# A change to a kernel

A Trainium2 kernel in raw Bass. Each change is traced through the code before it is run; then its result is given, and at the end why.

## The inputs

From the reference program:

~~~python
D_MODEL = 1024
BATCH = 1
SEQ = 256
DEPTH = 1
DEC_BATCH = 1
DEC_SEQ = 2048
PAST_LEN = 128
GRID_W = 64
EPS = 1e-6
N_HEADS = 8
N_KV_HEADS = 2
HEAD_DIM = 64
D_ATTN = N_HEADS * HEAD_DIM
D_KV = N_KV_HEADS * HEAD_DIM
Q_BLOCK = 128
ROPE_THETA = 10000.0
SSM_HEADS = 8
SSM_HEAD_DIM = 64
D_SSM = SSM_HEADS * SSM_HEAD_DIM
SSM_STATE = 64
SSM_GROUPS = 2
CONV_K = 5
CHUNK = 128
D_XBC = D_SSM + 2 * SSM_GROUPS * SSM_STATE
D_MIX = D_ATTN + D_SSM
D_IN_PROJ = D_ATTN + 2 * D_KV + D_SSM + D_XBC + 2 * SSM_HEADS
N_EGROUPS = 4
EXPERTS_PER_GROUP = 8
N_EXPERTS = N_EGROUPS * EXPERTS_PER_GROUP
TOP_K = 2
D_EXPERT = 512
MOE_BLOCK = 128
N_MOD = 6
kernel_name = "hymba_axial_gqa_bissd_hmoe_encoder"
~~~

The reference program's inputs, by name, type and shape:

~~~text
x_prompt: float32 [1, 256, 1024]
x_sample: float32 [1, 2048, 1024]
c_prompt: float32 [1, 1024]
c_sample: float32 [1, 1024]
w_ada: float32 [1, 1024, 6144]
b_ada: float32 [1, 6144]
norm1_g: float32 [1, 1024]
w_in: float32 [1, 1024, 2064]
q_norm_g: float32 [1, 64]
k_norm_g: float32 [1, 64]
attn_out_g: float32 [1, 512]
conv_w: float32 [1, 5, 1, 768]
conv_b: float32 [1, 768]
a_log: float32 [1, 2, 8]
dt_bias: float32 [1, 2, 8]
d_skip: float32 [1, 8]
ssm_norm_g: float32 [1, 512]
w_out: float32 [1, 1024, 1024]
norm2_g: float32 [1, 1024]
w_rg: float32 [1, 1024, 4]
b_rg: float32 [1, 4]
w_re: float32 [1, 4, 1024, 8]
b_re: float32 [1, 4, 8]
w1: float32 [1, 32, 1024, 512]
w3: float32 [1, 32, 1024, 512]
w2: float32 [1, 32, 512, 1024]
final_g: float32 [1024]
~~~

## The kernel

This version passes the check below. Parts that the changes do not touch are left out, as marked.

~~~python
import math
from contextlib import ExitStack
import numpy as np
import concourse.bass as bass
from concourse import mybir
F32 = mybir.dt.float32
I32 = mybir.dt.int32
F32R = mybir.dt.float32r
ALU = mybir.AluOpType
ACT = mybir.ActivationFunctionType
AX = mybir.AxisListType
P = 128
D = 1024
KC = D // P
# ... lines 15 to 18 left out
ST = 256
NST = T // ST
HD = 64
NH, NKV = 8, 2
NQK = NH + NKV
GRID_W = 64
THETA = 10000.0
SSM_H, SSM_G, SSM_N = 8, 2, 64
D_SSM = 512
D_XBC = D_SSM + 2 * SSM_G * SSM_N
XC = D_XBC // P
TAPS = 5
# ... lines 31 to 36 stand in the diff
NE = NG * EG
# ... lines 38 to 44 stand in the diff
def wait_alone(eng, sem, value, passed):
    if isinstance(value, int):
        wait(eng, sem, value)
    else:
        eng.wait_ge(sem, value)
        eng.sem_inc(passed, 1)
class Tally:
    def __init__(self, eng, sem):
        self.eng, self.sem, self.base, self.n = eng, sem, 0, 0
    def done(self, instruction):
        instruction.then_inc(self.sem, 1)
        self.n += 1
    def link(self, instruction):
        self.done(instruction)
        self.eng.wait_ge(self.sem, self.base + self.n)
    def here(self):
        return self.base + self.n
    def at(self, base):
# ... lines 63 to 68 stand in the diff
        def sb(name, shape, dt=F32):
            return ctx.enter_context(nc.sbuf_tensor(name, shape, dt))
# ... lines 71 to 92 stand in the diff
            for src in ("c_prompt", "c_sample", "norm1_g", "norm2_g", "conv_w", "conv_b", "attn_out_g", "ssm_norm_g"):
                n = math.prod(I[src].shape) // P
                flat = I[src]
# ... lines 96 to 98 left out
                sp.dma_start(rows[at:at + n, :], flat.rearrange("(r p) -> r p", p=P)).then_inc(rows_in, 16)
# ... lines 100 to 114 stand in the diff
            gp.memset(S["empty_slots"][:, :, 0], 0).then_inc(zeroed, 1)
            gp.memset(S["empty_slots"][:, :, 1], 2 * T).then_inc(zeroed, 1)
            gp.wait_ge(zeroed, 3)
            gp.memset(S["kT1"][HD:HD + 1, :, :].bitcast(F32), 1.0).then_inc(zeroed, 1)
            gp.wait_ge(zeroed, 4)
            gp.dma_start(R["row_ids"].rearrange("(p b) o -> p b o", p=P), S["empty_slots"][:, :, :]).then_inc(zero_out, 16)
# ... lines 121 to 173 stand in the diff
        for u in range(2):
# ... lines 175 to 177 left out
def input_phase(nc, I, S, R):
    ctx = ExitStack()
    with ctx:
        def sb(name, shape, dt=F32):
# ... lines 182 to 191 stand in the diff
        qr = sb("qk_rotated", [P, 2, NQK * HD])
        hst = sb("head_stat", [P, 2, 3, NQK])
        rope = sb("rope_tables", [P, S_SAMPLE // P, 2, HD // 2])
        gain = sb("qk_gain", [P, NQK, HD])
# ... lines 196 to 201 left out
        ps_x = ctx.enter_context(nc.psum_tensor("ps_x", [P, KC, P], F32))
        ps_q = ctx.enter_context(nc.psum_tensor("ps_qT", [P, NH, P], F32))
# ... lines 204 to 213 stand in the diff
        q_turned, k_turned, q_staged, k_kept = sem("q_turned"), sem("k_turned"), sem("q_staged"), sem("k_kept")
        conv_ready, tail_ready = sem("conv_ready"), sem("tail_ready")
        act_own, dve_own = sem("act_own"), sem("dve_own")
        block = ctx.enter_context(nc.Block())
        conv_rows = R["conv"].rearrange("(c p) t -> p c t", p=P)
# ... lines 219 to 230 stand in the diff
                sp.dma_start(gain[:, h0:h0 + n, :], src).then_inc(consts_in, 16)
# ... lines 232 to 238 stand in the diff
                    sp.dma_start(R["z"][rows, :], zs[:, j, :]).then_inc(z_out[j], 16)
                    wait_alone(sp, q_staged, s * 2 + j + 1, S["passed"])
                    sp.dma_start(R["qT"][:, :, rows], qTs[:, :, :]).then_inc(q_out, 16)
# ... lines 242 to 257 left out
            gp.memset(tail[:, :, :], 0.0).then_inc(pool_zero, 1)
# ... lines 259 to 265 stand in the diff
                own.link(act.activation(xhat[:, j, :], x[:, j, :], ACT.Square, accum_out=stat[:, j, 0:1]))
                own.link(act.activation(stat[:, j, 1:2], stat[:, j, 0:1], ACT.Ln, scale=1.0 / D, bias=S["eps"][:, :]))
                own.link(act.activation(stat[:, j, 2:3], stat[:, j, 1:2], ACT.Exp, scale=-0.5))
                act.activation(xhat[:, j, :], x[:, j, :], ACT.Identity, scale=stat[:, j, 2:3]).then_inc(xhat_ready, 1)
# ... lines 270 to 280 left out
            def head_rms(s, j):
                act.wait_ge(var_ready, s * 2 + j + 1)
                own.link(act.activation(hst[:, j, 1, :], hst[:, j, 0, :], ACT.Ln, scale=1.0 / HD, bias=S["eps"][:, :]))
                act.activation(hst[:, j, 2, :], hst[:, j, 1, :], ACT.Exp, scale=-0.5).then_inc(rms_ready, 1)
            def take_z(s, j):
# ... lines 286 to 296 stand in the diff
                    head_rms(s, j)
                    take_z(s, j)
                    if not (isinstance(s, int) and s == NST - 1):
# ... lines 300 to 308 left out
        def _(pe):
            w = S["w_in"]
            def turn_x(s, j):
                pe.wait_ge(xhat_ready, s * 2 + j + 1)
                wait(pe, n1_ready, s * 2 + j)
                for k in range(KC):
                    last = nc.tensor.transpose(ps_x[:, k, :], xhat[:, j, k * P:(k + 1) * P], S["ident"][:, :])
                last.then_inc(x_turned, 1)
            def project(p, j, r, parts):
                at = 0
                for c0, n in parts:
                    for k in range(KC):
                        last = nc.tensor.matmul(ps_o[:, r, at:at + n], n1T[:, p, k, j * P:(j + 1) * P], w[:, k, c0:c0 + n],
                                                start=(k == 0), stop=(k == KC - 1))
                    at += n
                last.then_inc(proj[r], 1)
            def project_xbc(s, p, r):
                for c in range(2):
                    c0 = C_XBC + (2 * r + c) * P
# ... lines 328 to 331 left out
            def turn_qk(s, j):
                wait_alone(pe, qr_ready, s * 2 + j + 1, S["passed"])
                wait_alone(pe, q_staged, s * 2 + j, S["passed"])
                for h in range(NH):
                    last = nc.tensor.transpose(ps_q[0:HD, h, :], qr[:, j, h * HD:(h + 1) * HD], S["ident"][:, :])
                last.then_inc(q_turned, 1)
                wait_alone(pe, k_kept, s * 2 + j, S["passed"])
# ... lines 339 to 358 stand in the diff
                pe.wait_ge(k_taken, s * 2 + 2)
# ... lines 360 to 366 left out
        def _(dve):
            own = Tally(dve, dve_own)
            split = Tally(dve, kq_own)
            PROLOGUE, FIRST, STEP = 1, 17, 13
# ... lines 371 to 378 stand in the diff
# ... lines 379 to 391 left out
                parts = [rot[:, n, :].rearrange("p (h a d) -> p h a d", h=NQK, a=2) for n in range(4)]
# ... lines 393 to 398 left out
            def keep_qk(s, j):
# ... lines 400 to 404 left out
                cols = bass.ds(s * ST + j * P, P)
# ... lines 406 to 423 left out
# ... lines 424 to 431 stand in the diff
                split.at(s * 4)
# ... lines 433 to 451 left out
def query_tiles(eng, n):
    for t in range(2 if n > 2 else 0):
        yield t, t
    if n > 4:
        with eng.Fori(1, n // 2 - 1) as i:
            for u in range(2):
# ... lines 458 to 464 stand in the diff
    GQ = NH // NKV
    W = GQ * P
    PART = min(512, KT * P)
    H = KT * P // PART
# ... lines 469 to 475 stand in the diff
    AFTER_LAST = range(NS, NS + D_OUT)
    ctx = ExitStack()
    with ctx:
        def sb(name, shape, dt=F32):
            return ctx.enter_context(nc.sbuf_tensor(f"{name}_{g}", shape, dt))
        def sem(name):
            return ctx.enter_context(nc.semaphore(f"{name}_{g}"))
# ... lines 483 to 485 left out
# ... lines 486 to 492 stand in the diff
# ... lines 493 to 495 left out
        ps_m = ctx.enter_context(nc.psum_tensor(f"ps_max_{g}", [P, 2, 512], F32))
        ps_s = ctx.enter_context(nc.psum_tensor(f"ps_scores_{g}", [P, 2, 1024], F32))
# ... lines 498 to 500 left out
        scores, exp_done, pv_done, acc_done = (sem(n) for n in ("scores", "exp_done", "pv_done", "acc_done"))
# ... lines 502 to 518 left out
        def _(sp):
            def load(dst, t, hi, done):
                rows = slice(0, HD) if hi else slice(HD, P)
# ... lines 522 to 529 left out
# ... lines 530 to 535 stand in the diff
                    load_q(t + 1, 1 - p)
                if not (isinstance(t, int) and t >= NQ - 2):
# ... lines 538 to 543 left out
            sp.wait_ge(o_taken, NQ * NKV)
# ... lines 545 to 550 stand in the diff
            def maximum(t, p, n):
                h, part = divmod(n, H)
# ... lines 553 to 556 left out
                k0 = first * P + part * PART
# ... lines 558 to 562 left out
                    last = nc.tensor.matmul(ps_m[HD:HD + 1, h // 4, (h % 4) * P:(h % 4 + 1) * P], nm[:, p, h:h + 1], S["ident"][:, :],
                                            start=(h % 4 == 0), stop=(h % 4 == 3), skip_group_check=True)
# ... lines 565 to 604 left out
            for t, p in query_tiles(pe, NQ):
                for n in range(NS):
# ... lines 607 to 611 left out
                    if n == ROW_STEP and not is_last(t):
# ... lines 613 to 618 stand in the diff
                act.wait_ge(row_ready, t + 1)
                act.activation(ql[HD:HD + 1, p, :, :], ps_m[HD:HD + 1, :, :].rearrange("p b (h n) -> p (b h) n", n=P), ACT.Copy).then_inc(q_ready, 1)
# ... lines 621 to 643 left out
        def _(dve):
# ... lines 645 to 680 left out
            nc.vector.tensor_tensor(fold[:, :], S["ident"][:, 0:HD], S["ident"][:, HD:P], ALU.add).then_inc(fold_ready, 1)
            for n in range(NM):
                maximum(0, 0, n)
            for t, p in query_tiles(dve, NQ):
                for n in range(NS):
# ... lines 686 to 688 left out
# ... lines 689 to 694 stand in the diff
def ssm_phase(nc, I, S, R):
    ctx = ExitStack()
    H, N2, W = SSM_H, 2 * SSM_H, D_SSM
    GW = W // SSM_G
    HG = SSM_H // SSM_G
    ACS, EA, DT, DTDE, CD = range(5)
    with ctx:
        def sb(name, shape, dt=F32):
            return ctx.enter_context(nc.sbuf_tensor(name, shape, dt))
        def sem(name):
            return ctx.enter_context(nc.semaphore(name))
        xb = S["x_and_B"][:, :].rearrange("p (c t) -> p c t", c=XC - 1)
        cT, stats, stb, y, masks = S["cT"], S["stats"], S["back_states"], S["y"], S["masks"]
        bias = sb("dt_bias_row", [P, N2])
# ... lines 709 to 731 left out
        xs_ready, sacs_ready, sm_ready, turned, xt_ready, cbm_ready, cbd_ready = (sem(n) for n in ("xs_ready", "sacs_ready", "sm_ready", "turned", "xt_ready", "cbm_ready", "cbd_ready"))
# ... lines 733 to 762 left out
                nc.gpsimd.tensor_tensor(sacs[:, :, :], S["ident"][:, :].rearrange("p (o n) -> p o n", o=1).to_broadcast([P, N2, P]),
                                        stats[:, bass.ds(c, 1), ACS, :].rearrange("p o h -> p (o h)").rearrange("p (h o) -> p h o", o=1).to_broadcast([P, N2, P]),
                                        ALU.mult).then_inc(sacs_ready, 1)
# ... lines 766 to 851 left out
                    nc.tensor.transpose(b_x[:, n * P:(n + 1) * P], xs[:, p, n, :], S["ident"][:, :])
                wait(pe, cbm_ready, c)
                nc.tensor.transpose(b_c[:, 0:P], xs[:, p, 4, :], S["ident"][:, :])
# ... lines 855 to 944 left out
            def weights(c, p, d):
                dve.wait_ge(cbm_ready, c + 1)
                dve.wait_ge(e_ready, c * 2 + d + 1)
                v4 = e[:, p, d].rearrange("p (g k) n -> p g k n", g=SSM_G)
                m4 = cbm[:, p, d].rearrange("p g (o n) -> p g o n", o=1).to_broadcast([P, SSM_G, HG, P])
                nc.vector.tensor_tensor(v4, v4, m4, ALU.mult).then_inc(g_ready, 1)
# ... lines 951 to 991 left out
    ctx = ExitStack()
    H, W = SSM_H, D_SSM
    GW, HG = W // SSM_G, SSM_H // SSM_G
    EA, CD = 1, 4
    SLOTS, PARTS = 4, 3
    with ctx:
        def sb(name, shape, dt=F32):
            return ctx.enter_context(nc.sbuf_tensor(name, shape, dt))
        def sem(name):
            return ctx.enter_context(nc.semaphore(name))
# ... lines 1002 to 1092 left out
    ctx = ExitStack()
    with ctx:
        def sb(name, shape, dt=F32):
            return ctx.enter_context(nc.sbuf_tensor(name, shape, dt))
        def sem(name):
            return ctx.enter_context(nc.semaphore(name))
# ... lines 1099 to 1115 left out
        ps_m = ctx.enter_context(nc.psum_tensor("ps_mixT", [P, KC, P], F32))
# ... lines 1117 to 1120 left out
        m_in, x_in, h_out, n2_out = ([sem(f"{n}{j}") for j in range(2)] for n in ("m_in", "res_in", "h_out", "n2_out"))
# ... lines 1122 to 1124 left out
        act_own, dve_own = sem("act_own_o"), sem("dve_own_o")
# ... lines 1126 to 1192 left out
                    last = nc.tensor.transpose(ps_m[:, k, :], m[:, p, k * P:(k + 1) * P], S["ident"][:, :])
# ... lines 1194 to 1198 left out
                    last = nc.tensor.transpose(ps_n[:, k, :], n2[:, p, k * P:(k + 1) * P], S["ident"][:, :])
                last.then_inc(n_turned, 1)
            def project(t, p):
                pe.wait_ge(mT_ready, t + 1)
                wait(pe, o_taken, t)
                for n in range(2):
                    for k in range(KC):
                        last = nc.tensor.matmul(ps_o[:, n * 512:(n + 1) * 512], mT[:, p, k, :], w[:, k, n * 512:(n + 1) * 512],
                                                start=(k == 0), stop=(k == KC - 1))
                last.then_inc(o_ready, 1)
# ... lines 1209 to 1278 left out
def load_weights(sp, I, S, e, j, names, done):
    for name in names:
        src = I[name][0, bass.ds(e, 1), :, :].rearrange("o (k p) n -> p (o k) n", p=P)
        n = D if name == "w2" else DE
        dst = S["w2"][:, j, :] if name == "w2" else S["w13"][:, j, ("w1", "w3").index(name), :]
        sp.dma_start(dst.rearrange("p (k n) -> p k n", n=n), src).then_inc(done, 16)
def route_phase(nc, I, S, R):
# ... lines 1286 to 1291 stand in the diff
        def sem(name):
            return ctx.enter_context(nc.semaphore(name))
# ... lines 1294 to 1309 left out
# ... lines 1310 to 1315 stand in the diff
            sem(n) for n in ("route_in", "route_chain", "route_act", "route_both", "route_counted", "slots_ready", "ids_ready", "tables_ready"))
        scattered = S["pool_dma"]["scattered"]
# ... lines 1318 to 1320 left out
        def _(sp):
# ... lines 1322 to 1332 stand in the diff
                gp.iota(ids[:, k, :, 0], [[P, NT]], base=0, channel_multiplier=1).then_inc(ids_ready, 1)
# ... lines 1334 to 1348 left out
        def _(pe):
            pe.wait_ge(loaded, 48)
            pe.wait_ge(both, 3)
            for n in range(2):
                part = big[:, 3, n * HT:(n + 1) * HT, :].rearrange("p c e -> p (c e)")
# ... lines 1354 to 1359 stand in the diff
            V = nc.vector
# ... lines 1361 to 1393 left out
            L(V.tensor_tensor(S["weights"][:, 1, :], S["weights"][:, 0, :], g1[:, 6, :], ALU.mult))
# ... lines 1395 to 1452 left out
# ... lines 1453 to 1458 stand in the diff
    MB = MAX_BLOCKS
    PIECES, RING, PW = 12, 3, 2048
    UP_END, DOWN_END = (3, 7), (9, 11)
    with ctx:
        def sb(name, shape, dt=F32):
            return ctx.enter_context(nc.sbuf_tensor(name, shape, dt))
        def sem(name):
            return ctx.enter_context(nc.semaphore(name))
# ... lines 1467 to 1481 left out
        ps_x = ctx.enter_context(nc.psum_tensor("ps_blockT", [P, KC // 2, P], F32))
# ... lines 1483 to 1486 left out
        xg_in, y_out = ([S["pool_dma"][f"{n}{j}"] for j in range(2)] for n in ("xg_in", "y_out"))
        idx_ready, didx_ready, yb_free = sem("idx_ready"), sem("didx_ready"), sem("yb_free")
        hi_done, lo_done, used, up_split, down_split = (sem(n) for n in ("w_hi_done", "w_lo_done", "w_used", "up_split", "down_split"))
        turned, xh_done, xl_done, sg_ready, h_ready, h_turned, hh_done, hl_done, y_taken = (
            sem(n) for n in ("block_turned", "xh_done", "xl_done", "sg_ready", "eh_ready", "h_turned", "hh_done", "hl_done", "y_taken"))
# ... lines 1492 to 1521 left out
# ... lines 1522 to 1529 stand in the diff
                gp.indirect_dma_start(xg[:, j, :], None, R["n2"], bass.IndirectOffsetOnAxis(ap=idx[:, j, 0:1], axis=0)).then_inc(xg_in[j], 16)
            def scatter(b, j, turn):
                nc.gpsimd.tensor_copy(didx[:, j, :].rearrange("p (a o) -> p a o", a=1), table[:, bass.ds(b, 1), :]).then_inc(didx_ready, 1)
# ... lines 1533 to 1537 left out
# ... lines 1538 to 1553 stand in the diff
            def turn(b, j, r, i):
                pe.wait_ge(xg_in[j], i * 16 + 16)
                wait(pe, xl_done, b * 2 + r)
                for k in range(KC // 2):
                    c0 = (r * KC // 2 + k) * P
                    last = nc.tensor.transpose(ps_x[:, k, :], xg[:, j, c0:c0 + P], S["ident"][:, :])
# ... lines 1560 to 1583 left out
                    last = nc.tensor.transpose(ps_h[:, c, :], hb[:, j, c * P:(c + 1) * P], S["ident"][:, :])
# ... lines 1585 to 1744 left out
    ctx = ExitStack()
    with ctx:
        def sb(name, shape, dt=F32):
            return ctx.enter_context(nc.sbuf_tensor(name, shape, dt))
        def sem(name):
            return ctx.enter_context(nc.semaphore(name))
# ... lines 1751 to 1761 left out
        ws_ready, a_ready, summed, gated, res_ready, st_ready, inv_ready, o_ready, act_own = (
            sem(n) for n in ("ws_ready", "a_ready", "summed", "gated", "res_ready", "st_ready_c", "inv_ready_c", "o_ready_c", "act_own_c"))
# ... lines 1764 to 1815 left out
            def weights(t, p, turn):
                wait(dve, summed, t - 2)
                dve_w = S["weights"][:, :, bass.ds(t, 1)].rearrange("p k o -> p (k o)")
                nc.vector.tensor_scalar(ws[:, p, :], dve_w, 1.0, None, ALU.mult).then_inc(ws_ready, 1)
# ... lines 1820 to 1839 left out
def clear_released(nc):
    numbers = sorted(nc.released_uncleared_semaphores)
    with nc.Block() as block:
        @block.gpsimd
        def _(gp):
            first = previous = numbers[0]
            for n in numbers[1:] + [None]:
                if n != previous + 1:
                    gp.sem_clear(range(first, previous + 1))
                    first = n
                previous = n if n is not None else previous
def program(nc, I, O):
    R = {name: nc.dram_tensor(f"scratch_{name}", shape, dt).ap() for name, shape, dt in (
        ("mod", (2, 6 * D), F32), ("qT", (P, NH, T), F32), ("z", (T, 512), F32), ("conv", (D_XBC, CONV_W), F32),
        ("mix", (T, D), F32), ("h", (T, D), F32), ("n2", (T, D), F32),
        ("y", (2 * T, D), F32), ("row_ids", (P * TABLE_BLOCKS, 2), I32))}
    S = {}
    keep = ExitStack()
    with keep:
        def sb(name, shape, dt=F32, stack=keep):
            S[name] = stack.enter_context(nc.sbuf_tensor(name, shape, dt))
        S["passed"] = keep.enter_context(nc.semaphore("passed"))
        S["pool_dma"] = {n: keep.enter_context(nc.semaphore(n)) for n in (
            "zero_out", "scattered", "xg_in0", "xg_in1", "y_out0", "y_out1")}
# ... lines 1864 to 1871 stand in the diff
        with mixer:
# ... lines 1873 to 1885 stand in the diff
            S["w_out"] = S["x_and_B"][:, 0:KC * D].rearrange("p (k n) -> p k n", k=KC)
            S["w_out_loaded"] = out.enter_context(nc.semaphore("w_out_loaded"))
# ... lines 1888 to 1897 left out
        sb("weights", [P, 2, NT])
# ... lines 1899 to 1932 left out
    I = {name: nc.dram_tensor(f"in_{name}", a.shape, mybir.dt.from_np(a.dtype), kind="ExternalInput").ap()
         for name, a in arrays.items()}
# ... lines 1935 to 1939 left out
~~~

## The check

Each version is built for the chip and then run in the instruction-level simulator with its race detector on. The run must end, and the outputs must be finite and agree with the reference within bounds. A version can fail by a data race, a semaphore race, a deadlock, NaN or inf, wrong values, a read of memory that it has not written, or a refusal by the build. The simulator fills memory that was never written with NaN and refuses most reads of bytes that still belong to an earlier tile.

## Change 1, to the kernel above

~~~diff
--- before.py
+++ after.py
@@ -31,6 +31,7 @@
 EPS = 1e-6
 C_Q, C_KV, C_Z, C_XBC, C_DT = 0, 512, 768, 1280, 2048
 D_PROJ = 2064
+W_IN_PARTS = ([(C_Q, 512)], [(C_KV, 256), (C_DT, 16)], [(C_Z, 512)], [(C_XBC, D_XBC)])
 CONV_BASE = (4, 268)
 CONV_W = CONV_BASE[1] + S_SAMPLE
 NG, EG = 4, 8
@@ -38,7 +39,9 @@
 DE = 512
 FC = DE // P
 MAX_BLOCKS = 2 * T // P + NE
-TABLE_BLOCKS = MAX_BLOCKS + 2
+MOD_FIRST, MOD_LAST, MOD_PART = 2 * D, 5 * D, 512
+MOD_SIDE = 3
+TABLE_BLOCKS = MAX_BLOCKS + 4
 def wait(eng, sem, value):
     if not (isinstance(value, int) and value <= 0):
         eng.wait_ge(sem, value)
@@ -63,6 +66,10 @@
         self.base, self.n = base, 0
 def rows_of(vector, n, length, offset=0):
     return bass.AP(tensor=vector.tensor, offset=offset, ap=[[0, n], [1, length]])
+def mod_cols(start, j):
+    return slice(start + j * MOD_PART, start + (j + 1) * MOD_PART)
+def side_rows(j):
+    return slice(j % MOD_SIDE * 32, j % MOD_SIDE * 32 + 2)
 def setup_phase(nc, I, S, R):
     ctx = ExitStack()
     with ctx:
@@ -71,22 +78,28 @@
         def sem(name):
             return ctx.enter_context(nc.semaphore(name))
         NV = 16 + 8 + 8 + TAPS * XC + XC + 4 + 4
+        HALF, SIDES = MOD_PART // 2, 2
         rows = sb("small_rows", [NV, P])
-        mrows = sb("mod_rows96", [96, P])
         sig = sb("c_sigmoid", [P, 16])
-        csilu = sb("c_silu", [P, 8, 2])
-        wada = sb("w_ada_tiles", [P, 3, KC, 512])
-        bada = sb("b_ada_rows", [2, 6 * D])
-        mrow = sb("mod_row", [2, 2, 512])
-        psum = ctx.enter_context(nc.psum_tensor("ps_setup", [P, 4, 512], F32))
+        csilu, x, xhat, stat, n1T = S["csilu"], S["x"], S["xhat"], S["norm_stat"], S["n1T"]
+        NJ = MOD_FIRST // MOD_PART
+        wada = sb("w_ada_tiles", [P, 3, KC, MOD_PART])
+        mod = sb("b_ada_and_mod", [P, NJ, HALF])
+        ps_c = ctx.enter_context(nc.psum_tensor("ps_cols", [P, 512], F32))
+        ps_m = ctx.enter_context(nc.psum_tensor("ps_mod", [P, 2, 512], F32))
+        ps_t = ctx.enter_context(nc.psum_tensor("ps_mod_cols", [P, 512], F32))
+        ps_x = ctx.enter_context(nc.psum_tensor("ps_x_first", [P, 2, KC, P], F32))
         rows_in, w_in_sem = sem("rows_in"), [sem(f"wada_in{n}") for n in range(3)]
+        bada_in = sem("b_ada_in")
         cols_ready, cols_done, silu_ready = sem("cols_ready"), sem("cols_done"), sem("silu_ready")
         sig_ready = sem("sig_ready")
-        mod_ready, mod_done, mod_out = sem("mod_ready"), sem("mod_done"), [sem("mod_out0"), sem("mod_out1")]
-        mrows_in, mcols_ready, act_done = sem("mrows_in"), sem("mcols_ready"), sem("act_done")
-        zeroed, zero_out, dve_s = sem("zeroed"), S["pool_dma"]["zero_out"], sem("dve_setup")
-        NJ = 6 * D // 512
+        mod_ready, mod_done, mod_turned = sem("mod_ready"), sem("mod_done"), sem("mod_turned")
+        act_own, affine_ready = sem("act_setup"), sem("norm_affine_ready")
+        zeroed, zero_out = sem("zeroed"), S["pool_dma"]["zero_out"]
         block = ctx.enter_context(nc.Block())
+        turned = [b[:, P:P + KC * 2].rearrange("p (j c g) -> p j c g", c=2, g=2) for b in (ps_c, ps_t)]
+        def side(h):
+            return slice(h * 32, h * 32 + 2)
         @block.sync
         def _(sp):
             at = 0
@@ -100,15 +113,24 @@
                 at += n
             assert at == NV
             sp.dma_start(S["ident"][:, :], I["const_ident"]).then_inc(rows_in, 16)
-            sp.dma_start(bada[:, :], rows_of(I["b_ada"], 2, 6 * D)).then_inc(rows_in, 16)
             wv = I["w_ada"].rearrange("l (k p) n -> p (l k) n", p=P)
-            for j in range(NJ):
+            def load_ada(j):
                 if j >= 3:
                     sp.wait_ge(mod_ready, j - 2)
-                sp.dma_start(wada[:, j % 3], wv[:, :, j * 512:(j + 1) * 512]).then_inc(w_in_sem[j % 3], 16)
-                if j == 2:
-                    wi = I["w_in"].rearrange("l (k p) n -> p (l k) n", p=P)
-                    sp.dma_start(S["w_in"][:, :, :], wi).then_inc(S["w_in_loaded"], 16)
+                sp.dma_start(wada[:, j % 3], wv[:, :, mod_cols(0, j)]).then_inc(w_in_sem[j % 3], 16)
+            load_ada(0)
+            for h in range(SIDES):
+                src = bass.AP(tensor=I["b_ada"].tensor, offset=h * HALF, ap=[[0, 2], [MOD_PART, NJ], [1, HALF]])
+                sp.dma_start(mod[side(h), :, :], src).then_inc(bada_in, 16)
+            for j in range(2):
+                sp.dma_start(x[:, j, :], I["x_prompt"][0, j * P:(j + 1) * P, :]).then_inc(S["x_in"][j], 16)
+            for j in range(1, NJ):
+                load_ada(j)
+            wi = I["w_in"].rearrange("l (k p) n -> p (l k) n", p=P)
+            for n, parts in enumerate(W_IN_PARTS):
+                for c0, width in parts:
+                    sp.dma_start(S["w_in"][:, :, c0:c0 + width], wi[:, :, c0:c0 + width]).then_inc(S["w_in_loaded"][n], 16)
+            sp.dma_start(S["w_ada_ahead"][:, :, :], wv[:, 0:KC // 2, mod_cols(MOD_FIRST, 0)]).then_inc(S["ada_ahead_in"], 16)
         @block.gpsimd
         def _(gp):
             gp.memset(S["eps"][:, :], EPS).then_inc(zeroed, 1)
@@ -121,53 +143,76 @@
             gp.wait_ge(zero_out, 16)
         @block.tensor
         def _(pe):
-            pe.wait_ge(rows_in, 16 * 10)
-            nc.tensor.transpose(psum[:, 0, 0:NV], rows[:, :], S["ident"][0:NV, 0:NV]).then_inc(cols_ready, 1)
+            def turn_x(j):
+                pe.wait_ge(S["xhat_ready"], j + 1)
+                for k in range(KC):
+                    last = nc.tensor.transpose(ps_x[:, j, k, :], xhat[:, j, k * P:(k + 1) * P], S["ident"][:, :])
+                last.then_inc(S["x_turned"], 1)
+            def modulate(j):
+                pe.wait_ge(w_in_sem[j % 3], 16 * (j // 3 + 1))
+                wait(pe, mod_done, SIDES * (j - 1))
+                for k in range(KC):
+                    for h in range(SIDES):
+                        last = nc.tensor.matmul(ps_m[side(h), j % 2, 0:HALF], csilu[:, k, :], wada[:, j % 3, k, h * HALF:(h + 1) * HALF],
+                                                start=(k == 0), stop=(k == KC - 1))
+                last.then_inc(mod_ready, 1)
+            def turn_mod(j):
+                pe.wait_ge(mod_done, SIDES * (j + 1))
+                for r in range(MOD_PART // P):
+                    h, c = divmod(r, HALF // P)
+                    last = nc.tensor.transpose(turned[h][:, j, c, :], mod[side(h), j, c * P:(c + 1) * P],
+                                               S["ident"][side(h), side(h)])
+                last.then_inc(mod_turned, 1)
+            pe.wait_ge(rows_in, 16 * 9)
+            nc.tensor.transpose(ps_c[:, 0:NV], rows[:, :], S["ident"][0:NV, 0:NV]).then_inc(cols_ready, 1)
             pe.wait_ge(silu_ready, 1)
             for j in range(NJ):
-                pe.wait_ge(w_in_sem[j % 3], 16 * (j // 3 + 1))
-                if j >= 2:
-                    pe.wait_ge(mod_done, j - 1)
-                for k in range(KC):
-                    last = nc.tensor.matmul(psum[0:2, 1 + j % 2, :], csilu[:, k, :], wada[:, j % 3, k, :],
-                                            start=(k == 0), stop=(k == KC - 1))
-                last.then_inc(mod_ready, 1)
-            pe.wait_ge(mrows_in, 16)
-            nc.tensor.transpose(psum[:, 3, 0:96], mrows[:, :], S["ident"][0:96, 0:96]).then_inc(mcols_ready, 1)
+                modulate(j)
+                if j > 0:
+                    turn_mod(j - 1)
+                if j >= NJ - 2:
+                    turn_x(j - (NJ - 2))
+            turn_mod(NJ - 1)
         @block.scalar
         def _(act):
+            own = Tally(act, act_own)
             act.wait_ge(cols_done, 1)
             act.activation(sig[:, :], S["cols"][:, 0:16], ACT.Sigmoid).then_inc(sig_ready, 1)
-            for j in range(NJ):
-                act.wait_ge(mod_done, j + 1)
-                act.dma_start(R["mod"][:, j * 512:(j + 1) * 512], mrow[:, j % 2, :]).then_inc(mod_out[j % 2], 16)
-            act.wait_ge(mod_out[0], 16 * (NJ // 2))
-            act.wait_ge(mod_out[1], 16 * (NJ // 2))
-            act.dma_start(mrows[:, :], R["mod"].rearrange("g (r p) -> (g r) p", p=P)).then_inc(mrows_in, 16)
+            act.wait_ge(zeroed, 1)
+            for j in range(2):
+                act.wait_ge(S["x_in"][j], 16)
+                own.link(act.activation(xhat[:, j, :], x[:, j, :], ACT.Square, accum_out=stat[:, j, 0:1]))
+                own.link(act.activation(stat[:, j, 1:2], stat[:, j, 0:1], ACT.Ln, scale=1.0 / D, bias=S["eps"][:, :]))
+                own.link(act.activation(stat[:, j, 2:3], stat[:, j, 1:2], ACT.Exp, scale=-0.5))
+                act.activation(xhat[:, j, :], x[:, j, :], ACT.Identity, scale=stat[:, j, 2:3]).then_inc(S["xhat_ready"], 1)
         @block.vector
         def _(dve):
-            own = Tally(dve, dve_s)
             dve.wait_ge(cols_ready, 1)
-            nc.vector.tensor_copy(S["cols"][:, :], psum[:, 0, 0:NV]).then_inc(cols_done, 1)
+            nc.vector.tensor_copy(S["cols"][:, :], ps_c[:, 0:NV]).then_inc(cols_done, 1)
             dve.wait_ge(cols_done, 1)
             dve.wait_ge(sig_ready, 1)
             nc.vector.tensor_tensor(csilu[:, :, :].rearrange("p k g -> p g k"),
                                     S["cols"][:, 0:16].rearrange("p (g k) -> p g k", g=2),
                                     sig[:, :].rearrange("p (g k) -> p g k", g=2), ALU.mult).then_inc(silu_ready, 1)
+            dve.wait_ge(bada_in, 16 * SIDES)
             for j in range(NJ):
                 dve.wait_ge(mod_ready, j + 1)
-                if j >= 2:
-                    dve.wait_ge(mod_out[j % 2], 16 * (j // 2))
-                nc.vector.tensor_tensor(mrow[:, j % 2, :], psum[0:2, 1 + j % 2, :],
-                                        bada[:, j * 512:(j + 1) * 512], ALU.add).then_inc(mod_done, 1)
-            dve.wait_ge(mcols_ready, 1)
-            mv = psum[:, 3, 0:96].rearrange("p (g m k) -> p g m k", g=2, m=6)
-            for n, (shift, scale, gain) in enumerate(((0, 1, 16), (3, 4, 24))):
-                for g in range(2):
-                    own.link(nc.vector.tensor_scalar(S["nscale"][:, n, g, :], mv[:, g, scale, :], 1.0, None, ALU.add))
-                    own.link(nc.vector.tensor_tensor(S["nscale"][:, n, g, :], S["nscale"][:, n, g, :],
-                                                     S["cols"][:, gain:gain + 8], ALU.mult))
-                    own.link(nc.vector.tensor_copy(S["nshift"][:, n, g, :], mv[:, g, shift, :]))
+                for h in range(SIDES):
+                    nc.vector.tensor_tensor(mod[side(h), j, :], ps_m[side(h), j % 2, 0:HALF], mod[side(h), j, :], ALU.add).then_inc(mod_done, 1)
+            dve.wait_ge(mod_turned, NJ)
+            for h in range(SIDES):
+                shift, scale = (turned[h][:, n * 2:n * 2 + 2].rearrange("p j c g -> p g j c") for n in range(2))
+                columns = lambda a: a.rearrange("p g (j h c) -> p h g j c", j=2, h=SIDES)[:, h]
+                gains = S["cols"][:, 16:24].rearrange("p (o k) -> p o k", o=1).to_broadcast([P, 2, KC])
+                nc.vector.tensor_copy(columns(S["nshift"][:, :, :]), shift).then_inc(affine_ready, 1)
+                nc.vector.scalar_tensor_tensor(columns(S["nscale"][:, :, :]), scale, 1.0, columns(gains), ALU.add, ALU.mult).then_inc(affine_ready, 1)
+            dve.wait_ge(affine_ready, 2 * SIDES)
+            for j in range(2):
+                dve.wait_ge(S["x_turned"], j + 1)
+                for k in range(KC):
+                    last = nc.vector.tensor_scalar(n1T[:, 0, k, j * P:(j + 1) * P], ps_x[:, j, k, :], S["nscale"][:, 0, k:k + 1],
+                                                   S["nshift"][:, 0, k:k + 1], ALU.mult, ALU.add)
+                last.then_inc(S["n1_ready"], 1)
 def steps(eng):
     yield 0, 0, 0
     with eng.Fori(0, (NST - 3) // 2) as i:
@@ -182,10 +227,7 @@
             return ctx.enter_context(nc.sbuf_tensor(name, shape, dt))
         def sem(name):
             return ctx.enter_context(nc.semaphore(name))
-        x = sb("x_tiles", [P, 2, D])
-        xhat = sb("xhat", [P, 2, D])
-        stat = sb("norm_stat", [P, 2, 3])
-        n1T = sb("n1T", [P, 2, KC, ST])
+        x, xhat, stat, n1T = S["x"], S["xhat"], S["norm_stat"], S["n1T"]
         qk = sb("qk_raw", [P, 2, NQK * HD])
         qn = sb("qk_norm", [P, 2, NQK * HD])
         rot = sb("rotary_parts", [P, 4, NQK * HD // 2])
@@ -204,10 +246,10 @@
         ps_k = ctx.enter_context(nc.psum_tensor("ps_kT", [P, 4, P], F32))
         ps_o = ctx.enter_context(nc.psum_tensor("ps_proj", [P, 3, 512], F32))
         consts_in, pool_zero = sem("consts_in"), sem("pool_zero")
-        x_in, z_out = ([sem(f"{n}{j}") for j in range(2)] for n in ("x_in", "z_out"))
+        x_in, z_out = S["x_in"], [sem(f"z_out{j}") for j in range(2)]
         q_out = sem("q_out")
         conv_stored, tail_stored, kq_own = sem("conv_stored"), sem("tail_stored"), sem("qk_split")
-        xhat_ready, x_turned, n1_ready = sem("xhat_ready"), sem("x_turned"), sem("n1_ready")
+        xhat_ready, x_turned, n1_ready = S["xhat_ready"], S["x_turned"], S["n1_ready"]
         proj = [sem(f"proj_ready{r}") for r in range(3)]
         q_taken, k_taken, z_staged, raw_ready = sem("q_taken"), sem("k_taken"), sem("z_staged"), sem("raw_ready")
         var_ready, rms_ready, qr_ready = sem("head_var_ready"), sem("head_rms_ready"), sem("qr_ready")
@@ -219,12 +261,10 @@
         SAMPLE_STEPS = range(1, NST)
         @block.sync
         def _(sp):
-            def load_x(s, g):
+            def load_x(s):
                 for j in range(2):
-                    src = I["x_sample"][0, bass.ds((s - 1) * ST + j * P, P), :] if g else I["x_prompt"][0, j * P:(j + 1) * P, :]
                     wait_alone(sp, xhat_ready, s * 2 - 1 + j, S["passed"])
-                    sp.dma_start(x[:, j, :], src).then_inc(x_in[j], 16)
-            load_x(0, 0)
+                    sp.dma_start(x[:, j, :], I["x_sample"][0, bass.ds((s - 1) * ST + j * P, P), :]).then_inc(x_in[j], 16)
             sp.dma_start(rope[:, :, :, :], I["const_rope"]).then_inc(consts_in, 16)
             for h0, n, name in ((0, NH, "q_norm_g"), (NH, NKV, "k_norm_g")):
                 src = bass.AP(tensor=I[name].tensor, offset=0, ap=[[0, P], [0, n], [1, HD]])
@@ -232,7 +272,7 @@
             for s, p, g in steps(sp):
                 last = isinstance(s, int) and s == NST - 1
                 if not last:
-                    load_x(s + 1, 1)
+                    load_x(s + 1)
                 for j in range(2):
                     rows = bass.ds(s * ST + j * P, P)
                     wait_alone(sp, z_staged, s * 2 + j + 1, S["passed"])
@@ -259,7 +299,7 @@
         @block.scalar
         def _(act):
             own = Tally(act, act_own)
-            PROLOGUE, STEP = 6, 8
+            STEP = 8
             def norm(s, j):
                 act.wait_ge(x_in[j], (s + 1) * 16)
                 wait(act, x_turned, s * 2 + j - 1)
@@ -286,11 +326,8 @@
                 act.wait_ge(proj[2], s * 3 + j + 1)
                 wait(act, z_out[j], s * 16)
                 act.activation(zs[:, j, :], ps_o[:, 2, :], ACT.Copy).then_inc(z_staged, 1)
-            norm(0, 0)
-            norm(0, 1)
-            assert own.n == PROLOGUE
             for s, p, g in steps(act):
-                own.at(PROLOGUE + s * STEP)
+                own.at(s * STEP)
                 for j in range(2):
                     take_q(s, j)
                     take_kv(s, j)
@@ -339,20 +376,24 @@
                 for h in range(NKV):
                     last = nc.tensor.transpose(ps_k[0:HD, h, :], qr[:, j, (NH + h) * HD:(NH + h + 1) * HD], S["ident"][:, :])
                 last.then_inc(k_turned, 1)
-            pe.wait_ge(S["w_in_loaded"], 16)
-            turn_x(0, 0)
-            turn_x(0, 1)
+            def weights(s, n):
+                if isinstance(s, int) and s == 0:
+                    pe.wait_ge(S["w_in_loaded"][n], 16 * len(W_IN_PARTS[n]))
             for s, p, g in steps(pe):
                 pe.wait_ge(n1_ready, s * 2 + 2)
                 for j in range(2):
                     wait(pe, q_taken, s * 2 + 1) if j else wait(pe, raw_ready, s * 3 - 2)
-                    project(p, j, 0, [(C_Q, 512)])
+                    weights(s, 0)
+                    project(p, j, 0, W_IN_PARTS[0])
                     if j == 1:
                         turn_qk(s, 0)
                     wait(pe, k_taken, s * 2 + 1) if j else wait(pe, raw_ready, s * 3 - 1)
-                    project(p, j, 1, [(C_KV, 256), (C_DT, 16)])
+                    weights(s, 1)
+                    project(p, j, 1, W_IN_PARTS[1])
                     wait(pe, z_staged, s * 2 + 1) if j else wait(pe, raw_ready, s * 3)
-                    project(p, j, 2, [(C_Z, 512)])
+                    weights(s, 2)
+                    project(p, j, 2, W_IN_PARTS[2])
+                weights(s, 3)
                 pe.wait_ge(q_taken, s * 2 + 2)
                 project_xbc(s, p, 0)
                 turn_qk(s, 1)
@@ -371,8 +412,8 @@
             def affine(s, p, g, j):
                 dve.wait_ge(x_turned, s * 2 + j + 1)
                 for k in range(KC):
-                    last = nc.vector.tensor_scalar(n1T[:, p, k, j * P:(j + 1) * P], ps_x[:, k, :], S["nscale"][:, 0, g, k:k + 1],
-                                                   S["nshift"][:, 0, g, k:k + 1], ALU.mult, ALU.add)
+                    last = nc.vector.tensor_scalar(n1T[:, p, k, j * P:(j + 1) * P], ps_x[:, k, :], S["nscale"][:, g, k:k + 1],
+                                                   S["nshift"][:, g, k:k + 1], ALU.mult, ALU.add)
                 last.then_inc(n1_ready, 1)
             def heads(s, g, j):
                 dve.wait_ge(q_taken, s * 2 + j + 1)
@@ -424,8 +465,6 @@
             own.link(nc.vector.tensor_scalar(gain[:, 0:NH, :], gain[:, 0:NH, :], HD ** -0.5, None, ALU.mult))
             dve.wait_ge(pool_zero, 1)
             nc.vector.sem_inc(conv_ready, 1)
-            affine(0, 0, 0, 0)
-            affine(0, 0, 0, 1)
             for s, p, g in steps(dve):
                 last = isinstance(s, int) and s == NST - 1
                 own.at(PROLOGUE + FIRST + (s - 1) * STEP if g else PROLOGUE)
@@ -458,7 +497,7 @@
                 yield i * 2 + u, u
     for t in (n - 2, n - 1):
         yield t, t % 2
-def attention_phase(nc, S, R, g):
+def attention_phase(nc, I, S, R, g):
     first = NT0 * g
     NQ = (NT - NT0) if g else NT0
     KT = NQ
@@ -469,7 +508,8 @@
     NM = NH * H
     HALF = KT // 2
     NS = NKV * HALF
-    SLOTS = 8
+    SLOTS = 8 if g else 4
+    NJ = 0 if g else (MOD_LAST - MOD_FIRST) // MOD_PART
     M_STEPS = max(1, NS - 2)
     ROW_STEP = NS - 2 if NS > 4 else NS - 1
     D_ADD, D_PV, D_OT, D_TURN, D_OUT = (1, 2, 3, 4, 5) if HALF > 5 else [1] * 5
@@ -486,7 +526,13 @@
         mx = sb("part_max", [P, 2, NH, H])
         nm = sb("neg_max", [P, 2, NH])
         pf = sb("probs", [P, SLOTS, 2 * W])
-        acc = sb("prob_sums", [P, 2 * W])
+        acc = sb("prob_sums", [P, 2 * W]) if HALF > 1 else None
+        if NJ:
+            wada = sb("w_ada_rest", [P, NJ * KC - KC // 2, MOD_PART])
+            bada = sb("b_ada_rest", [P, NJ // MOD_SIDE, MOD_PART])
+            mrow = sb("mod_row_rest", [P, NJ // MOD_SIDE, MOD_PART])
+            ada_in, bada_in = [sem(f"ada_rest_in{n}") for n in range(NJ // MOD_SIDE)], sem("b_ada_rest_in")
+            mod_ready, mod_done, mod_out = sem("mod_rest_ready"), sem("mod_rest_done"), sem("mod_rest_out")
         accf = sb("prob_sums_folded", [P, NKV, GQ, P])
         oT = sb("attn_T", [P, NKV, GQ, P])
         den = sb("denominators", [P, NKV, GQ])
@@ -530,6 +576,11 @@
             load_for_max(0, 0)
             load_q(0, 0)
             load_for_max(1, 1)
+            wv = I["w_ada"].rearrange("l (k p) n -> p (l k) n", p=P)
+            for j in range(NJ):
+                sp.dma_start(bada[side_rows(j), j // MOD_SIDE, :], rows_of(I["b_ada"], 2, MOD_PART, MOD_FIRST + j * MOD_PART)).then_inc(bada_in, 16)
+                k0 = 0 if j else KC // 2
+                sp.dma_start(wada[:, j * KC + k0 - KC // 2:(j + 1) * KC - KC // 2, :], wv[:, k0:, mod_cols(MOD_FIRST, j)]).then_inc(ada_in[j // MOD_SIDE], 16)
             for t, p in query_tiles(sp, NQ):
                 if not is_last(t):
                     wait_alone(sp, scores, t * NS, S["passed"])
@@ -545,6 +596,11 @@
             sp.dma_start(R["mix"][(NQ + first - 1) * P:(NQ + first) * P, 0:NH * HD], ob[:, 1, :, :].rearrange("p h d -> p (h d)")).then_inc(stored[1], 16)
             for p in range(2):
                 sp.wait_ge(stored[p], 16 * NQ // 2)
+            for j in range(NJ):
+                sp.wait_ge(mod_done, j + 1)
+                sp.dma_start(R["mod"][:, mod_cols(MOD_FIRST, j)], mrow[side_rows(j), j // MOD_SIDE, :]).then_inc(mod_out, 16)
+            if NJ:
+                sp.wait_ge(mod_out, 16 * NJ)
         @block.tensor
         def _(pe):
             kT1, kT2 = S["kT1"], S["kT2"]
@@ -613,6 +669,17 @@
                         row(t + 1, 1 - p)
             for step in AFTER_LAST:
                 follow(NQ - 1, 1, step)
+            for n in range(NJ // MOD_SIDE):
+                pe.wait_ge(ada_in[n], 16 * MOD_SIDE)
+                if n == 0:
+                    pe.wait_ge(S["ada_ahead_in"], 16)
+                    pe.wait_ge(exp_done, NQ * NS)
+                for k in range(KC):
+                    for j in range(n * MOD_SIDE, (n + 1) * MOD_SIDE):
+                        at = j * KC + k - KC // 2
+                        w = wada[:, at, :] if at >= 0 else S["w_ada_ahead"][:, k, :]
+                        last = nc.tensor.matmul(ps_s[side_rows(j), n, 0:MOD_PART], S["csilu"][:, k, :], w, start=(k == 0), stop=(k == KC - 1))
+                last.then_inc(mod_ready, 1)
         @block.scalar
         def _(act):
             def take_row(t, p):
@@ -689,6 +756,11 @@
                     follow(t, p, n)
             for step in AFTER_LAST:
                 follow(NQ - 1, 1, step)
+            for j in range(NJ):
+                dve.wait_ge(mod_ready, j // MOD_SIDE + 1)
+                dve.wait_ge(bada_in, 16 * NJ)
+                nc.vector.tensor_tensor(mrow[side_rows(j), j // MOD_SIDE, :], ps_s[side_rows(j), j // MOD_SIDE, 0:MOD_PART],
+                                        bada[side_rows(j), j // MOD_SIDE, :], ALU.add).then_inc(mod_done, 1)
         @block.gpsimd
         def _(gp):
             gp.memset(ones[:, :], 1.0).then_inc(ones_ready, 1)
@@ -1286,6 +1358,7 @@
     ctx = ExitStack()
     NR = NG + NE
     MB = TABLE_BLOCKS
+    NJ = (6 * D - MOD_LAST) // MOD_PART
     with ctx:
         def sb(name, shape, dt=F32):
             return ctx.enter_context(nc.sbuf_tensor(name, shape, dt))
@@ -1310,6 +1383,11 @@
         ebi = sb("block_expert_int", [P, MB], I32)
         bt = S["block_table"]
         ids = sb("assignment_ids", [P, 2, NT, 2], I32)
+        wada = sb("w_ada_last", [P, NJ, KC, MOD_PART])
+        bada = sb("b_ada_last", [P, MOD_PART])
+        mrow = sb("mod_row_last", [P, MOD_PART])
+        ps_g = ctx.enter_context(nc.psum_tensor("ps_mod_last", [P, MOD_PART], F32))
+        ada_in, mod_ready, mod_done, mod_out = (sem(n) for n in ("ada_last_in", "mod_last_ready", "mod_last_done", "mod_last_out"))
         ps_r = ctx.enter_context(nc.psum_tensor("ps_ranks", [P, 2, 512], F32))
         ps_t = ctx.enter_context(nc.psum_tensor("ps_totals", [P, 2, 512], F32))
         loaded, chain, act_s, both, counted, slots_ready, ids_ready, tables_ready = (
@@ -1322,11 +1400,19 @@
             sp.dma_start(rank_w[:, :], I["const_rank"]).then_inc(loaded, 16)
             sp.dma_start(ones[:, :], I["const_masks"][:, 2, :]).then_inc(loaded, 16)
             sp.dma_start(tables[:, :], rows_of(I["const_tables"], P, 12 + MB)).then_inc(loaded, 16)
+            for j in range(NJ):
+                cols = mod_cols(MOD_LAST, j)
+                sp.dma_start(bada[side_rows(j), :], rows_of(I["b_ada"], 2, MOD_PART, cols.start)).then_inc(ada_in, 16)
+                sp.dma_start(wada[:, j], I["w_ada"].rearrange("l (k p) n -> p (l k) n", p=P)[:, :, cols]).then_inc(ada_in, 16)
             sp.wait_ge(tables_ready, 1)
             for j in range(2):
                 e = sp.value_load(S["turn_expert"][0:1, j:j + 1], min_val=0, max_val=NE - 1)
                 load_weights(sp, I, S, e, j, ("w1", "w3"), S["up_in"][j])
                 load_weights(sp, I, S, e, j, ("w2",), S["down_in"][j])
+            for j in range(NJ):
+                sp.wait_ge(mod_done, j + 1)
+                sp.dma_start(R["mod"][:, mod_cols(MOD_LAST, j)], mrow[side_rows(j), :]).then_inc(mod_out, 16)
+            sp.wait_ge(mod_out, 16 * NJ)
         @block.gpsimd
         def _(gp):
             for k in range(2):
@@ -1354,6 +1440,11 @@
                 nc.tensor.matmul(ps_r[:, n, 0:HT * NE], rank_w[:, :], part, start=True, stop=True)
                 last = nc.tensor.matmul(ps_t[:, n, 0:HT * NE], ones[:, :], part, start=True, stop=True)
             last.then_inc(counted, 1)
+            pe.wait_ge(ada_in, 32 * NJ)
+            for k in range(KC):
+                for j in range(NJ):
+                    last = nc.tensor.matmul(ps_g[side_rows(j), :], S["csilu"][:, k, :], wada[:, j, k, :], start=(k == 0), stop=(k == KC - 1))
+            last.then_inc(mod_ready, 1)
         @block.vector
         def _(dve):
             own = Tally(dve, chain)
@@ -1453,6 +1544,10 @@
             L(V.tensor_tensor(turns[:, 1, :], turns[:, 1, :], turns[:, 2, :], ALU.add))
             L(V.tensor_copy(S["turn_expert"][:, :], turns[:, 0, :]))
             V.tensor_copy(S["first_block"][:, 0:NE], turns[:, 1, :]).then_inc(tables_ready, 1)
+            dve.wait_ge(mod_ready, 1)
+            dve.wait_ge(ada_in, 32 * NJ)
+            for j in range(NJ):
+                V.tensor_tensor(mrow[side_rows(j), :], ps_g[side_rows(j), :], bada[side_rows(j), :], ALU.add).then_inc(mod_done, 1)
             dve.wait_ge(tables_ready, 1)
 def expert_phase(nc, I, S, R):
     ctx = ExitStack()
@@ -1522,8 +1617,7 @@
         def _(gp):
             n = pairs(gp)
             def gather(b, j, turn):
-                if not isinstance(turn, int):
-                    wait_alone(gp, xg_in[j], turn * 16, S["passed"])
+                wait_alone(gp, xg_in[j], turn * 16, S["passed"])
                 nc.gpsimd.tensor_copy(idx[:, j, :].rearrange("p (a o) -> p a o", a=1), table[:, bass.ds(b, 1), :]).then_inc(idx_ready, 1)
                 wait_alone(gp, idx_ready, b + 1, S["passed"])
                 wait_alone(gp, turned, b * 2 - 2, S["passed"])
@@ -1538,16 +1632,17 @@
             gp.wait_ge(table_in, 16)
             gather(0, 0, 0)
             gather(1, 1, 0)
+            gather(2, 0, 1)
             with gp.Fori(0, n) as i:
-                for j in range(2):
-                    gather(i * 2 + 2 + j, j, i + 1)
+                gather(i * 2 + 3, 1, i + 1)
+                gather(i * 2 + 4, 0, i + 2)
                 for j in range(2):
                     scatter(i * 2 + j, j, i)
                 for j in range(2):
                     gp.wait_ge(y_out[j], i * 16 + 16)
                     gp.sem_inc(yb_free, 1)
             for j in range(2):
-                wait_alone(gp, xg_in[j], n * 16 + 16, S["passed"])
+                wait_alone(gp, xg_in[j], n * 16 + (32 - 16 * j), S["passed"])
         @block.tensor
         def _(pe):
             n = pairs(pe)
@@ -1864,8 +1959,9 @@
         sb("ident", [P, P])
         sb("eps", [P, 1])
         sb("cols", [P, 16 + 8 + 8 + TAPS * XC + XC + 4 + 4])
-        sb("nscale", [P, 2, 2, KC])
-        sb("nshift", [P, 2, 2, KC])
+        sb("csilu", [P, 8, 2])
+        sb("nscale", [P, 2, KC])
+        sb("nshift", [P, 2, KC])
         sb("dt_raw", [P, NT, 2 * SSM_H])
         sb("empty_slots", [P, TABLE_BLOCKS, 2], I32)
         mixer = ExitStack()
@@ -1873,13 +1969,22 @@
             sb("kT1", [HD + 1, NKV, T], F32R, stack=mixer)
             sb("kT2", [P, NKV, T], F32R, stack=mixer)
             sb("v", [P, NT, NKV * HD], stack=mixer)
+            sb("w_ada_ahead", [P, KC // 2, MOD_PART], stack=mixer)
+            S["ada_ahead_in"] = mixer.enter_context(nc.semaphore("ada_ahead_in"))
             with ExitStack() as first:
                 sb("w_in", [P, KC, D_PROJ], stack=first)
-                S["w_in_loaded"] = first.enter_context(nc.semaphore("w_in_loaded"))
+                S["w_in_loaded"] = [first.enter_context(nc.semaphore(f"w_in_loaded{n}")) for n in range(len(W_IN_PARTS))]
+                sb("x", [P, 2, D], stack=first)
+                sb("xhat", [P, 2, D], stack=first)
+                sb("norm_stat", [P, 2, 3], stack=first)
+                sb("n1T", [P, 2, KC, ST], stack=first)
+                S["x_in"] = [first.enter_context(nc.semaphore(f"x_in{j}")) for j in range(2)]
+                for name in ("xhat_ready", "x_turned", "n1_ready"):
+                    S[name] = first.enter_context(nc.semaphore(name))
                 setup_phase(nc, I, S, R)
                 input_phase(nc, I, S, R)
             for g in range(2):
-                attention_phase(nc, S, R, g)
+                attention_phase(nc, I, S, R, g)
         sb("logits", [P, NT, NG + NE])
         with ExitStack() as out:
             sb("x_and_B", [P, (XC - 1) * T], stack=out)
~~~

### Trace

1. Hunks, in order.
 - Constants: `W_IN_PARTS`, `MOD_FIRST/LAST/PART`, `MOD_SIDE`. `TABLE_BLOCKS` goes from +2 to +4.
 - Helpers: `mod_cols`, `side_rows`.
 - Setup: only modulation columns 0:2048 remain (NJ=4), split over partitions 0 and 32. `ps_c`, `ps_m`, `ps_t` and `ps_x` are new PSUM. The first norm and `n1T` move in, and `w_in` loads in four groups.
 - Input phase: the prologue norm, transposes and affine are removed. `own` has base 0, and there are weight waits per group.
 - Attention: for g=0, six modulation pieces in `ps_s`. `SLOTS` is 4 and `acc` is optional.
 - Route: two last pieces in `ps_g`.
 - Expert: gathers run three blocks ahead, with new drain counts.
 - Program: `csilu`, smaller `nscale`/`nshift`, `w_ada_ahead`, shared x buffers and semaphores.

2. Setup PSUM. `ps_c` 1 bank, `ps_m` 2, `ps_t` 1, and `ps_x` 2*8*128*4 = 8 KiB = 4 banks. The sum is exactly 8.

3. Setup SBUF, in bytes per partition.
 - Kept: ident 512, eps 4, cols 304, csilu 64, nscale and nshift 128, dt_raw 1152, empty_slots 72*8 = 576; 2740.
 - Mixer (T=2304): 18432+18432+9216+8192 = 54272.
 - `first`: 66048+8192+8192+24+16384 = 98840.
 - Setup: rows 512, sig 64, wada 49152, mod 4096; 53824.
 - Total 209676, against about 208 KiB. That leaves about 3,100, and rounding about twenty tensors to 32 bytes costs under 640. It fits.

4. Setup counts. `rows_in` is eight sources plus ident = 9 DMAs, matching `16 * 9`. `bada_in` is two DMAs, with the wait at 32. `load_ada(3)` waits `mod_ready` 1, which frees slot 0, and `modulate(3)` waits 32 on that slot's semaphore. All counts agree.

5. Can `modulate(j)` overwrite a bank that VectorE still reads? j=2 waits `mod_done` 2 (both sides of j=0); j=3 waits 4. Adjacent j use different banks. The two sides are output partitions 0 and 32, separate quadrants, so each `start` clears only its own bits. The bank is free each time.

6. `turn_mod` uses input rows 0:2 and 32:34, thus two row tiles. The Trainium skill's PSUM page warns that different row tiles must not write one bank at once. Here h=0 goes to `ps_c` and h=1 to `ps_t`. The `ident` block (32:34, 32:34) is a 2x2 identity on the same start partition. `ps_c` columns 128:144 lie beyond NV=76, and the earlier copy of `ps_c` precedes `silu_ready`. VectorE reads both banks only after `mod_turned` 4, when no later write goes there.

7. Column order. The bias source offset is h*256 + 512*j, as in the matmul. Transposed column block k is 4j+2h+c. `columns` splits KC as (j h c), 2 by 2 by 2, and n=0 takes pieces 0,1 (shift) and n=1 takes 2,3 (scale). `scalar_tensor_tensor` gives (scale+1)*gain. Values are right.

8. Is that `scalar_tensor_tensor` legal? It has one PSUM and one SBUF input, fp32, starting at partition 0. Its output keeps three free dims (g step 8, j step 4, c step 1), which do not merge. `tensor_tensor` in `weights` of the ssm phase has three (m4). The Trainium skill names `s3s3d3_tt` as three 3-D patterns without an immediate, and does not say how many dims the form with immediates has. This stays a residual build risk.

9. First norm. ACT waits `zeroed` 1; the eps memset is the first Pool increment in order. Square, Ln and Exp are linked, then Identity raises `xhat_ready`. PE turns x0 after modulate 2 and x1 after modulate 3. VectorE waits `affine_ready` 4 before using the scales. PE waits only on DMA, ACT and earlier VectorE work, so no cycle exists.

10. Handover to input. Setup leaves `x_in[j]`=16, `xhat_ready`=2, `x_turned`=2, `n1_ready`=2. PE at s=0 needs `n1_ready` 2. SP loading s=1 waits `xhat_ready` 1+j. ACT norm(1,j) waits `x_in` 32 and `x_turned` 1+j. PE turn_x(1,j) waits `n1_ready` 2+j. Middle s=4: `x_in` 80, one DMA per step after the first. These are the old values. ACT links per step are 2*3 norms + 2 head_rms = 8, so base `s * STEP` is right once the six prologue links are gone. VectorE's `affine` has no links, so its PROLOGUE of 1 stands.

11. `w_in` groups. Group 1 has two DMAs and waits 32; the others wait 16. The columns 0:512, 512:768 with 2048:2064, 768:1280 and 1280:2048 cover all 2064. `steps` first yields the integer 0, so every group is waited on before its first matmul; later steps follow on PE.

12. Attention g=0. KT=2, HALF=1, NS=2, NJ=6. Tile j=0 lands at wada 0:4 with k 4..7, and k 0..3 come from `w_ada_ahead`; j=5 ends at 44, the allocated size. Each `ada_in[n]` gets three DMAs (48), and `bada_in` six (96). `ps_s[:, n, 0:512]` is one bank per n, and pieces sit at partitions 0, 32, 64 with full K. PE waits `exp_done` 4, all tiles' steps (2*2), so ACT has finished reading. VectorE reads n=0 while PE writes n=1, another bank. At most four score steps exist, one per slot. Uses of `acc` at HALF=1 are left out. The g=0 additions, 90112+8192, are partly countered by four fewer slots.

13. Readers of `R["mod"]` are left out. Columns 2048:5120 are stored with `mod_out` 96 waited at the end of attention, and 5120:6144 in route with 32 waited. Columns 0:2048 are consumed in setup.

14. Route. `ps_g` makes 5 banks. Four DMAs give `ada_in` 64 = 32*NJ, waited by PE and VectorE. PE raises `mod_ready` after `counted`, VectorE adds after `tables_ready`, and SP's weight loads need only `tables_ready`. No cycle. `const_tables` now has width 84; its construction is left out.

15. Expert gathers. Slot 0 gets blocks 0,2,...,2n+2, so n+2 gathers and 16n+32; slot 1 gets n+1 and 16n+16. The drain matches. Index reuse: gather(4,0,2) waits `xg_in[0]` 32, block 2's completion. Buffer reuse: gather(b) waits `turned` 2b-2, block b-2 turned. With 68 blocks, n=34 and the last index is 70, inside 72.

16. Does the last gather ever get its wait? i=n-1 issues block 2n+2, which needs `turned` 4n+2: block 2n must be turned, though only 0..2n-1 are computed. If PE turns one block ahead, the count reaches 4n+2; if not, Pool hangs. PE's loop is left out. Its `turn(b, j, r, i)` takes the trip count separately from b, which fits a look-ahead, but does not prove it. Earlier trips: gather(4) needs block 2 turned before scatter(0). Blocks 0 and 1 have their own output buffers, so reaching that transpose needs no scatter from this trip.

17. Forecast. Every printed count, bank and extent closes. Two risks remain, in the order met: the three-dim pattern of `scalar_tensor_tensor` at build, then the final `turned` wait of gather(2n+2). The riskiest new access is the pair of row tiles in `turn_mod`, closed by `turned = [... for b in (ps_c, ps_t)]`. A pass is the likelier result.

Verdict before the run: it passes the check (chance of passing: 70 in 100).

### Result

The version was refused by the build.

~~~text
AssertionError: scalar_tensor_tensor: in1 lowers to [[76, 128], [0, 2], [4, 2], [1, 2]], which has 3 free dimensions of more than one element; the compiler back end takes at most two besides the partition dimension (contiguous dimensions merge: slice or rearrange the operand so that they do, or issue one scalar_tensor_tensor per outer index) (the compiler back end: "ScalarTensorTensor instruction requires 2D or 3D inputs")
  line 2042, in kernel: program(nc, I, O)
  line 1984, in program: setup_phase(nc, I, S, R)
  line 188, in setup_phase: @block.vector
  line 208, in _: nc.vector.scalar_tensor_tensor(columns(S["nscale"][:, :, :]), scale, 1.0, columns(gains), ALU.add, ALU.mult).then_inc(affine_ready, 1)
~~~

## Trying a fix

Step 8 found this risk. The refused `in1` is `columns(gains)`: steps 0, 4 and 1 over g, j and c do not merge, giving three free dimensions where two are allowed. One instruction per g leaves j and c, with three increments per side to be awaited.

~~~diff
--- before.py
+++ after.py
@@ -206,6 +206,7 @@
                 gains = S["cols"][:, 16:24].rearrange("p (o k) -> p o k", o=1).to_broadcast([P, 2, KC])
                 nc.vector.tensor_copy(columns(S["nshift"][:, :, :]), shift).then_inc(affine_ready, 1)
-                nc.vector.scalar_tensor_tensor(columns(S["nscale"][:, :, :]), scale, 1.0, columns(gains), ALU.add, ALU.mult).then_inc(affine_ready, 1)
-            dve.wait_ge(affine_ready, 2 * SIDES)
+                for g in range(2):
+                    nc.vector.scalar_tensor_tensor(columns(S["nscale"][:, :, :])[:, g], scale[:, g], 1.0, columns(gains)[:, g], ALU.add, ALU.mult).then_inc(affine_ready, 1)
+            dve.wait_ge(affine_ready, 3 * SIDES)
             for j in range(2):
                 dve.wait_ge(S["x_turned"], j + 1)
~~~

Fixing g leaves at most two free dimensions in the output and both inputs. Each side now adds one copy and two scale increments, so six in all, matching `3 * SIDES`. No storage is added. The preceding three-dimension copy already got past the build at this point. The main remaining danger is the last gather's `turned` wait on PE code not shown, along with anything in later phases that the early refusal hid. A pass remains likelier. Chance of passing: 73 in 100.

The patched version passed the check.

The pass confirms that one `scalar_tensor_tensor` per g satisfies the build and that six increments match `3 * SIDES`; it was not run on a chip. The patch cures the fault for the check at the price of two more instructions. One phrase is false: the "three-dimension copy" has two free dimensions once merged, g with j in its output and j with c in its source. It needs no mending.

## Why change 1 failed

The rule comes from the message: for `scalar_tensor_tensor` the back end takes at most two free dimensions of more than one element, counted per operand after contiguous ones merge. Only the broadcast gain operand breaks it, because a step of 0 over g cannot merge with j. Before the change, each g had its own `tensor_scalar` and `tensor_tensor` on eight contiguous columns, so every operand had one free dimension.

On a chip. The build refuses this version, so no program exists and nothing reaches a chip.

The trace in hindsight. Step 8 reached the right line and the right question, then left the matter as "a residual build risk". Its count was for the wrong operand and was false: of the output it says "g step 8, j step 4, c step 1, which do not merge", yet g and j do merge, since 8 is 4 times 2. It never wrote out the pairs of `in1`.

It also leaned on a three-free-dimension `tensor_tensor` in the ssm phase's `weights` and on the `s3s3d3_tt` layout. Neither speaks for `scalar_tensor_tensor`. The Trainium skill's page on DVE scalar operands says that layout has no immediate, and this call passes `1.0`, so it takes another form, as step 8 itself allowed.

Step 17 then called a pass likelier, although it listed this risk first. Its other risk, the `turned` wait of step 16, did not come about: the patched version leaves those lines as they were and passes.

To carry over. When a change adds a `scalar_tensor_tensor`, write out every operand's [step, count] pairs after slicing and broadcasting, merge contiguous ones, and require at most two free dimensions; a `tensor_tensor` with three is no evidence for it.
